# Attention start-up: waits for the second key/query buffer's rope rows, mask rows and zero rows moved into the head loop

A Trainium2 kernel in raw Bass, reviewed for correctness before it was run.

## The reference

~~~python
import math
import jax, jax.numpy as jnp
from jax import lax
import numpy as np
D_MODEL = 1024
BATCH = 1
SEQ = 2048
DEPTH = 1
CHUNK = 64
Q_BLOCK = 128
MLA_HEADS = 8
QK_NOPE_DIM = 64
QK_ROPE_DIM = 32
V_HEAD_DIM = 64
Q_LORA_RANK = 256
KV_LORA_RANK = 128
ROPE_THETA = 10000.0
ATTN_WIDTH = MLA_HEADS * V_HEAD_DIM
CONV_GROUPS = 8
CONV_DIM = D_MODEL // 2
CONV_WIDTH = 3
MIX_WIDTH = ATTN_WIDTH + CONV_DIM
IN_SIZES = (Q_LORA_RANK, KV_LORA_RANK, QK_ROPE_DIM, CONV_DIM, CONV_DIM, CONV_DIM)
IN_COLS = sum(IN_SIZES)
IN_OFFSETS = tuple(int(v) for v in np.cumsum(IN_SIZES)[:-1])
N_GROUPS = 4
EXPERTS_PER_GROUP = 8
N_EXPERTS = N_GROUPS * EXPERTS_PER_GROUP
TOP_K = 2
D_EXPERT = 256
DISPATCH_BLOCK = 128
N_MOD = 6
RMS_EPS = 1e-6
NEG_INF = -1e30
kernel_name = 'hymba_mla_shortconv_hmoe_adaln_block'
def rms_norm(x, g):
    xf = x.astype(jnp.float32)
    y = xf * lax.rsqrt(jnp.mean(xf * xf, axis=-1, keepdims=True) + RMS_EPS)
    return (y * g.astype(jnp.float32)).astype(x.dtype)
def modulate(h, shift, scale):
    return h * (1.0 + scale[:, None, :]) + shift[:, None, :]
def rope_tables(positions):
    inv_freq = 1.0 / (ROPE_THETA ** (jnp.arange(0, QK_ROPE_DIM, 2, dtype=jnp.float32) / QK_ROPE_DIM))
    ang = positions.astype(jnp.float32)[..., None] * inv_freq
    return jnp.cos(ang), jnp.sin(ang)
def apply_rope(x, cos, sin):
    xf = x.astype(jnp.float32)
    x1, x2 = xf[..., : QK_ROPE_DIM // 2], xf[..., QK_ROPE_DIM // 2:]
    return jnp.concatenate([x1 * cos - x2 * sin, x2 * cos + x1 * sin], axis=-1).astype(x.dtype)
def mla_mixer(q_c, kv_c, k_r, positions, q_norm_g, kv_norm_g, w_uq, w_uk, w_uv):
    B, S, _ = q_c.shape
    H, DN, DR, DV = MLA_HEADS, QK_NOPE_DIM, QK_ROPE_DIM, V_HEAD_DIM
    q = (rms_norm(q_c, q_norm_g) @ w_uq).reshape(B, S, H, DN + DR)
    q_nope, q_rope = q[..., :DN], q[..., DN:]
    kv = rms_norm(kv_c, kv_norm_g)
    k_nope = (kv @ w_uk).reshape(B, S, H, DN)
    v = (kv @ w_uv).reshape(B, S, H, DV)
    cos, sin = rope_tables(positions)
    q_rope = apply_rope(q_rope, cos[:, :, None, :], sin[:, :, None, :])
    k_rope = apply_rope(k_r, cos, sin)
    nq = S // Q_BLOCK
    qn_b = q_nope.reshape(B, nq, Q_BLOCK, H, DN).transpose(1, 0, 2, 3, 4)
    qr_b = q_rope.reshape(B, nq, Q_BLOCK, H, DR).transpose(1, 0, 2, 3, 4)
    k_chunk = jnp.arange(S) // CHUNK
    sm_scale = 1.0 / math.sqrt(DN + DR)
    def attend_block(args):
        qn, qr, bi = args
        s = (jnp.einsum('bqhd,bkhd->bhqk', qn, k_nope)
             + jnp.einsum('bqhr,bkr->bhqk', qr, k_rope)).astype(jnp.float32) * sm_scale
        q_chunk = (bi * Q_BLOCK + jnp.arange(Q_BLOCK)) // CHUNK
        allowed = k_chunk[None, :] <= q_chunk[:, None]
        s = jnp.where(allowed[None, None], s, NEG_INF)
        p = jax.nn.softmax(s, axis=-1).astype(v.dtype)
        return jnp.einsum('bhqk,bkhd->bqhd', p, v)
    out = lax.map(attend_block, (qn_b, qr_b, jnp.arange(nq)))
    return out.transpose(1, 0, 2, 3, 4).reshape(B, S, ATTN_WIDTH)
def short_conv_mixer(u, b_gate, c_gate, conv_w, conv_b):
    z = c_gate * u
    rhs = conv_w.reshape(CONV_WIDTH, 1, CONV_DIM).astype(z.dtype)
    zc = lax.conv_general_dilated(z, rhs, window_strides=(1,), padding=[(CONV_WIDTH - 1, 0)],
                                  dimension_numbers=('NWC', 'WIO', 'NWC'),
                                  feature_group_count=CONV_DIM)
    return b_gate * (zc + conv_b)
def hier_moe(h, w_rg, b_rg, w_re, b_re, w_gate, w_up, w_down):
    B, S, D = h.shape
    T = B * S
    hf = h.reshape(T, D)
    g_logits = (hf @ w_rg + b_rg).astype(jnp.float32)
    g_prob = jax.nn.softmax(g_logits, axis=-1)
    g_idx = jnp.argmax(g_logits, axis=-1)
    p_group = jnp.take_along_axis(g_prob, g_idx[:, None], axis=1)[:, 0]
    e_logits = (hf @ w_re + b_re).astype(jnp.float32).reshape(T, N_GROUPS, EXPERTS_PER_GROUP)
    e_sel = jnp.take_along_axis(e_logits, g_idx[:, None, None], axis=1)[:, 0]
    top_v, top_i = lax.top_k(e_sel, TOP_K)
    gates = jax.nn.softmax(top_v, axis=-1) * p_group[:, None]
    expert = g_idx[:, None] * EXPERTS_PER_GROUP + top_i
    A = T * TOP_K
    flat_e = expert.reshape(A)
    flat_tok = jnp.repeat(jnp.arange(T, dtype=jnp.int32), TOP_K)
    flat_w = gates.reshape(A)
    order = jnp.argsort(flat_e)
    se, stok, sw = flat_e[order], flat_tok[order], flat_w[order]
    counts = jnp.bincount(flat_e, length=N_EXPERTS)
    starts = jnp.cumsum(counts) - counts
    padded = (counts + DISPATCH_BLOCK - 1) // DISPATCH_BLOCK * DISPATCH_BLOCK
    pend = jnp.cumsum(padded)
    pstarts = pend - padded
    dest = pstarts[se] + (jnp.arange(A) - starts[se])
    n_blocks = -(-A // DISPATCH_BLOCK) + N_EXPERTS
    R = n_blocks * DISPATCH_BLOCK
    buf_tok = jnp.full((R,), T, dtype=jnp.int32).at[dest].set(stok)
    buf_w = jnp.zeros((R,), jnp.float32).at[dest].set(sw)
    blk_e = jnp.minimum(jnp.searchsorted(pend, jnp.arange(n_blocks) * DISPATCH_BLOCK, side='right'),
                        N_EXPERTS - 1)
    h_pad = jnp.concatenate([hf, jnp.zeros((1, D), hf.dtype)], axis=0)
    def expert_block(args):
        tok, e = args
        xb = h_pad[tok]
        a = jax.nn.silu(xb @ w_gate[e]) * (xb @ w_up[e])
        return a @ w_down[e]
    out = lax.map(expert_block, (buf_tok.reshape(n_blocks, DISPATCH_BLOCK), blk_e))
    out = out.reshape(R, D) * buf_w[:, None].astype(out.dtype)
    y = jnp.zeros((T + 1, D), out.dtype).at[buf_tok].add(out)
    return y[:T].reshape(B, S, D)
def setup_inputs(seed: int = 0) -> dict:
    key = jax.random.key(seed)
    ks = jax.random.split(key, 28)
    L, D = DEPTH, D_MODEL
    f32 = jnp.float32
    def nrm(k, shape, scale):
        return jax.random.normal(k, shape, f32) * scale
    def gain(k, shape):
        return 1.0 + 0.02 * jax.random.normal(k, shape, f32)
    offsets = jax.random.randint(ks[2], (BATCH, 1), 0, 4096, dtype=jnp.int32)
    positions = offsets + jnp.arange(SEQ, dtype=jnp.int32)[None, :]
    return {
        'x': jax.random.normal(ks[0], (BATCH, SEQ, D), f32),
        'c': jax.random.normal(ks[1], (BATCH, D), f32),
        'positions': positions,
        'w_ada': nrm(ks[3], (L, D, N_MOD * D), 0.3 * D ** -0.5),
        'b_ada': nrm(ks[4], (L, N_MOD * D), 0.02),
        'norm1_g': gain(ks[5], (L, D)),
        'w_in': nrm(ks[6], (L, D, IN_COLS), D ** -0.5),
        'q_norm_g': gain(ks[7], (L, Q_LORA_RANK)),
        'kv_norm_g': gain(ks[8], (L, KV_LORA_RANK)),
        'w_uq': nrm(ks[9], (L, Q_LORA_RANK, MLA_HEADS * (QK_NOPE_DIM + QK_ROPE_DIM)), Q_LORA_RANK ** -0.5),
        'w_uk': nrm(ks[10], (L, KV_LORA_RANK, MLA_HEADS * QK_NOPE_DIM), KV_LORA_RANK ** -0.5),
        'w_uv': nrm(ks[11], (L, KV_LORA_RANK, MLA_HEADS * V_HEAD_DIM), KV_LORA_RANK ** -0.5),
        'conv_w': nrm(ks[12], (L, CONV_WIDTH, CONV_DIM), CONV_WIDTH ** -0.5),
        'conv_b': nrm(ks[13], (L, CONV_DIM), 0.02),
        'attn_out_g': gain(ks[14], (L, ATTN_WIDTH)),
        'conv_out_g': gain(ks[15], (L, CONV_DIM)),
        'w_out': nrm(ks[16], (L, MIX_WIDTH, D), MIX_WIDTH ** -0.5),
        'norm2_g': gain(ks[17], (L, D)),
        'w_router_group': nrm(ks[18], (L, D, N_GROUPS), D ** -0.5),
        'b_router_group': nrm(ks[19], (L, N_GROUPS), 0.01),
        'w_router_expert': nrm(ks[20], (L, D, N_EXPERTS), D ** -0.5),
        'b_router_expert': nrm(ks[21], (L, N_EXPERTS), 0.01),
        'w_exp_gate': nrm(ks[22], (L, N_EXPERTS, D, D_EXPERT), D ** -0.5),
        'w_exp_up': nrm(ks[23], (L, N_EXPERTS, D, D_EXPERT), D ** -0.5),
        'w_exp_down': nrm(ks[24], (L, N_EXPERTS, D_EXPERT, D), D_EXPERT ** -0.5),
        'final_g': gain(ks[25], (D,)),
    }
def reference(x, c, positions, w_ada, b_ada, norm1_g, w_in, q_norm_g, kv_norm_g, w_uq, w_uk, w_uv,
              conv_w, conv_b, attn_out_g, conv_out_g, w_out, norm2_g, w_router_group, b_router_group,
              w_router_expert, b_router_expert, w_exp_gate, w_exp_up, w_exp_down, final_g):
    c_act = jax.nn.silu(c)
    for l in range(DEPTH):
        mod = c_act @ w_ada[l] + b_ada[l]
        sh1, sc1, g1, sh2, sc2, g2 = jnp.split(mod, N_MOD, axis=-1)
        h = modulate(rms_norm(x, norm1_g[l]), sh1, sc1)
        proj = h @ w_in[l]
        q_c, kv_c, k_r, u, b_gate, c_gate = jnp.split(proj, IN_OFFSETS, axis=-1)
        attn = mla_mixer(q_c, kv_c, k_r, positions, q_norm_g[l], kv_norm_g[l], w_uq[l], w_uk[l], w_uv[l])
        conv = short_conv_mixer(u, b_gate, c_gate, conv_w[l], conv_b[l])
        mixed = jnp.concatenate([rms_norm(attn, attn_out_g[l]), rms_norm(conv, conv_out_g[l])], axis=-1)
        x = x + g1[:, None, :] * (mixed @ w_out[l])
        h2 = modulate(rms_norm(x, norm2_g[l]), sh2, sc2)
        x = x + g2[:, None, :] * hier_moe(h2, w_router_group[l], b_router_group[l], w_router_expert[l],
                                          b_router_expert[l], w_exp_gate[l], w_exp_up[l], w_exp_down[l])
    return rms_norm(x, final_g)
_drawn_inputs = setup_inputs
def setup_inputs(seed=0):
    import zlib
    import numpy as np
    out = dict(_drawn_inputs(seed))
    spreads = {}
    factors = {'norm1_g': 8.0,
     'q_norm_g': 8.0,
     'kv_norm_g': 8.0,
     'conv_b': 38.903,
     'attn_out_g': 8.0,
     'conv_out_g': 8.0,
     'norm2_g': 8.0,
     'b_router_group': 8.0,
     'b_router_expert': 8.0,
     'final_g': 7.792}
    for name, (base, spread) in spreads.items():
        noise = np.random.default_rng([zlib.crc32(name.encode()), seed]).standard_normal(out[name].shape)
        drawn = base * np.exp(spread * noise) if base else spread * noise
        out[name] = __import__('jax').numpy.asarray(drawn.astype(out[name].dtype))
    for name, factor in factors.items():
        out[name] = (out[name] * factor).astype(out[name].dtype)
    return out
~~~

## The kernel before

This version passed the check below.

Parts that the change does not touch are left out, as marked.

~~~python
import math
from contextlib import ExitStack
import numpy as np
import concourse.bass as bass
from concourse import mybir
P = 128
F32 = mybir.dt.float32
F32R = mybir.dt.float32r
BF16 = mybir.dt.bfloat16
I32 = mybir.dt.int32
ALU = mybir.AluOpType
ACT = mybir.ActivationFunctionType
AX = mybir.AxisListType
D = 1024
KD = D // P
S = 2048
NT = S // P
NG = 4
GT = NT // NG
GW = GT * P
HEADS = 8
NOPE = 64
ROPE = 32
QKD = NOPE + ROPE
VD = 64
QR = 256
KQ = QR // P
KVR = 128
ATTN = HEADS * VD
CONV = 512
NCH = CONV // P
TAPS = 3
NEXP = 32
NGRP = 4
EPG = NEXP // NGRP
FE = 256
KF = FE // P
CAP = 192
CAPB = CAP - P
ROUNDS = -(-S // CAP)
MARKS = 6
EPS = 1e-6
BIG = 1e30
SM = 1.0 / math.sqrt(QKD)
C_ID, C_ONE, C_TRI, C_FOLD = 0, 128, 256, 384
C_FREQ, C_TURN, C_PHASE, C_SIGN, C_PART = 448, 449, 450, 451, 452
C_SLOT, C_EXP, C_GRP, C_RND = 456, 648, 680, 684
C_DUMP = 696
C_ROWS = C_DUMP + NEXP
C_SMALL = C_ROWS
C_ALL = C_ROWS + 1024
R_BADA, R_N1, R_N2, R_AO, R_CO, R_Q, R_KV, R_CW, R_CB, R_ALL = 0, 48, 56, 64, 68, 72, 74, 75, 87, 91
TWO_PI = 2 * math.pi
# ... lines 54 to 57 left out
ROUND = 1.5 * 2**23
PI_IN = 3.1415925
def constants():
# ... lines 61 to 67 left out
    c[64:, C_FREQ] = np.tile(freq, 4)
# ... lines 69 to 110 left out
KR_COL = QR + KVR
U_COL = KR_COL + ROPE
B_COL = U_COL + CONV
C_COL = B_COL + CONV
SLICES = 4 + 3 * NCH
KR_SLICE = 3
SLICE_COL = [0, P, QR, None] + [c + g * P for g in range(NCH) for c in (U_COL, C_COL, B_COL)]
USERS = ["q0", "q1", "kv", "kr", "sumq", "u0", "sumkv", "c0", "fold", "b0"] + [
    f"{c}{g}" for g in range(1, NCH) for c in "ucb"]
SLICE_USER = ["q0", "q1", "kv", "kr"] + [f"{c}{g}" for g in range(NCH) for c in "ucb"]
NU = len(USERS)
ACT_USERS = [u for u in USERS if u in ("q0", "q1", "kv") or u[0] == "u"]
OUT_USERS = [f"b{g}" for g in range(NCH)]
DVE_USERS = [u for u in USERS if u not in ACT_USERS + OUT_USERS]
TURN_AFTER = 5
LATE = 32
LATE_W = 4 * D // LATE
LATE_HALVES = 4 * D // 512
def project(nc, T, st):
    with ExitStack() as ctx:
        sb = lambda name, shape, dt=F32: ctx.enter_context(nc.sbuf_tensor(name, shape, dt))
        sem = lambda name: st["done_sems"].append(ctx.enter_context(nc.semaphore(name))) or st["done_sems"][-1]
        cst, cols, modc, csil, g1row, g2row, fgrow, cs, qn, kvn, KR, mix_dram, mod_dram = (st[k] for k in (
            "cst", "cols", "modc", "csil", "g1row", "g2row", "fgrow", "cs", "qn", "kvn", "KR", "mix_dram", "mod_dram"))
        with ExitStack() as early:
            wada_all = early.enter_context(nc.sbuf_tensor("wada", [P, 2, KD * D], F32))
# ... lines 137 to 153 left out
        bank = ctx.enter_context(nc.psum_tensor("pbank", [P, 8, 512], F32))
# ... lines 155 to 250 left out
        def _(po):
            M = Steps(po, mod_step)
# ... lines 253 to 271 left out
        def _(pe):
# ... lines 273 to 280 left out
            def free_half(n, user):
                U = made(n, user) - 1
                if U >= 4:
                    pe.wait_ge(*read_by((U - 4) // NU, USERS[(U - 4) % NU]))
            def product(n, s):
                S = n * SLICES + s
# ... lines 287 to 333 left out
        def _(ve):
            V = Steps(ve, dve_step)
# ... lines 336 to 470 left out
        def _(act):
            A = Steps(act, silu_done)
# ... lines 473 to 529 left out
                    split_slice(n * SLICES + s + 2)
                    if s == 0:
                        evacuate(n, "q0", qn[:, 0, at(n)], 0)
                    if s == 1:
                        squares(n + 1, (0, 1))
                        evacuate(n, "q1", qn[:, 1, at(n)], 1)
                    if s == 2:
                        act.wait_ge(angle_ready, n + 1)
                        A(act.activation(cs[:, at(n)], cs[:, at(n)], ACT.Sin), sines_done)
                        squares(n + 1, (2, 3))
                        evacuate(n, "kv", kvn[:, at(n)], 2)
                    if s == 3:
                        root_x(n + 1)
                    if s in (4, 7, 10, 13):
                        copy_u(n, (s - 4) // 3)
                    if s == 5:
                        root(n, 0)
                    if s == 6:
                        root(n, 1)
                    if 0 <= s - TURN_AFTER - 1 < KD:
                        copy_in(n + 1, s - TURN_AFTER - 1)
GQ = 4
GROUPS = NT // GQ
STEP_OF = [(g, kt) for g in range(GROUPS) for kt in range(GQ * (g + 1))]
STEPS_HEAD = len(STEP_OF)
CHUNK_OF = [(i, n) for i in range(NT) for n in range(i // GQ + 1)]
assert len(CHUNK_OF) == STEPS_HEAD
AHEAD = 20
LEAD = 1
TILE_END = [CHUNK_OF.index((i, i // GQ)) for i in range(NT)]
SPREAD = [TILE_END[GQ * (g + 1) - 1] + 2 - AHEAD for g in range(GROUPS)]
SPREAD_AT = {m % STEPS_HEAD: (g, m < 0) for g, m in enumerate(SPREAD)}
MAXIMA_AHEAD = sum(c < AHEAD for c in TILE_END)
GROUPS_AHEAD = sum(m < 0 for m in SPREAD)
PART_AT = {2 + 3 * c: c for c in range(8)}
KEYS_AFTER, QUERIES_SPLIT_AFTER, QUERIES_REST_AFTER = 1, 2, 3
V_PARTS = NT // 4
V_AT = [(1, STEPS_HEAD - NT + 4 * (v + 1)) if v < V_PARTS - 1 else (0, 1) for v in range(V_PARTS)]
V_EARLY = V_PARTS - 1
V_EARLY_AFTER, V_EARLY_BANK = (1, 2, 5), (0, 1, 4)
def attend(nc, T, st):
    with ExitStack() as ctx:
        sb = lambda name, shape, dt=F32: ctx.enter_context(nc.sbuf_tensor(name, shape, dt))
        sem = lambda name: ctx.enter_context(nc.semaphore(name))
        cst, cols, cs, qn, kvn, KR, mix_dram = (st[k] for k in (
            "cst", "cols", "cs", "qn", "kvn", "KR", "mix_dram"))
        Qhi, Qlo = sb("Qhi", [P, 2, S], F32R), sb("Qlo", [P, 2, S], F32R)
        Khi, Klo = sb("Khi", [P, 2, S], F32R), sb("Klo", [P, 2, S], F32R)
        VV = sb("VV", [P, NT, 4, VD])
        probs = KR
        qf, turned_q = sb("qf", [P, 2, 512]), sb("turned_q", [P, 512])
        diag, onesr = sb("diag", [P, 2, 512], F32R), sb("onesr", [P, P], F32R)
        rs, on = sb("rs", [VD, 512]), sb("on", [VD, 2, 512])
        wuq, wuk, wuv = (st[k] for k in ("wuq", "wuk", "wuv"))
        wq, wk = sb("wq", [P, 2, KQ, P]), sb("wk", [P, 2, NOPE])
        cmax, nmax = sb("cmax", [P, 2, 4]), sb("nmax", [P, NT])
        bank = ctx.enter_context(nc.psum_tensor("tbank", [P, 8, 512], F32))
        scores, plain, outp, made, spread = bank[:, 0:2], bank[:, 2:4], bank[:, 4:6], bank[:, 6], bank[:, 7]
        rope_ready, rows_act, rows_pool, rope_rest, filled = (sem(n) for n in (
            "rope_ready", "rows_act", "rows_pool", "rope_rest", "filled"))
        weights_ready, made_done, vmade_done, made_dve, v_copied = (sem(n) for n in (
            "weights_ready", "made_done", "vmade_done", "made_dve", "v_copied"))
        ld_rows, exp_done = sem("ld_rows"), sem("exp_done")
        khi_done, qf_ready, qhi_done, qlo_done = (sem(n) for n in ("khi_done", "qf_ready", "qhi_done", "qlo_done"))
        plain_done, plain_read, max_ready, diag_ready, spread_done, neg_copied = (sem(n) for n in (
            "plain_done", "plain_read", "max_ready", "diag_ready", "spread_done", "neg_copied"))
        scores_done, out_done, out_free = (sem(n) for n in ("scores_done", "out_done", "out_free"))
        stored = [sem("on_stored0"), sem("on_stored1")]
        dve_step, passed_pool = sem("dve_step2"), st["passed_pool"]
        block = ctx.enter_context(nc.Block())
        def key_cols(i, n):
            return min(512, (i + 1) * P - n * 512)
        def first_tile(g, kt):
            return max(kt - GQ * g, 0)
        def step_of(ap, m):
            if m == STEPS_HEAD - 1:
                return ap[:, 3 * 512:3 * 512 + P]
            return ap[:, m % 3 * 512 + first_tile(*STEP_OF[m]) * P:(m % 3 + 1) * 512]
        def chunk_at(m):
            return (m + AHEAD) % STEPS_HEAD, m + AHEAD >= STEPS_HEAD
        def maxima_before(m):
            return sum(chunk_at(k)[0] in TILE_END for k in range(m))
        @block.sync
        def _(sp):
            for k in range(2):
                sp.dma_start(qf[QKD:QKD + 1 + GQ, k], T["consts"][QKD:QKD + 1 + GQ, C_ROWS + k * 512:C_ROWS + (k + 1) * 512]
                             ).then_inc(ld_rows, 16)
            sp.sem_inc(stored[0], 16)
            for s in st["done_sems"]:
                sp.sem_clear(s)
            with sp.Fori(0, HEADS // 2) as hp:
                for b in range(2):
                    for g in range(GROUPS):
                        sp.wait_ge(out_free, hp * 2 * GROUPS + (b * GROUPS + g + 2))
                        sp.dma_start(mix_dram[VD * b:VD * (b + 1), bass.ds(hp, 1), g * 512:(g + 1) * 512],
                                     on[:, (g + 1) % 2:(g + 1) % 2 + 1]).then_inc(stored[(g + 1) % 2], 16)
            sp.wait_ge(stored[0], 16 * (HEADS * GROUPS // 2 + 1))
            sp.wait_ge(stored[1], 16 * HEADS * GROUPS // 2)
        @block.tensor
        def _(pe):
            def make(c, b):
                n = c // 2
                if c % 2 == 0:
                    ins = pe.matmul(made[0:NOPE], wk[:, b], kvn[:, n * 512:(n + 1) * 512], start=True, stop=True)
                else:
                    for k in range(KQ):
                        ins = pe.matmul(made, wq[:, b, k], qn[:, k, n * 512:(n + 1) * 512],
                                        start=k == 0, stop=k == KQ - 1)
                ins.then_inc(made_done, 1)
            def make_values(v, pair, out=made):
                for j in range(4):
                    t = v * 4 + j
                    ins = pe.matmul(out[:, j * P:(j + 1) * P], kvn[:, t * P:(t + 1) * P],
                                    wuv[:, bass.ds(pair * 2 * VD, 2 * VD)], start=True, stop=True)
                ins.then_inc(vmade_done, 1)
            def plain_scores(chunk, b, seq):
                i, n = CHUNK_OF[chunk]
                w = key_cols(i, n)
                if not (isinstance(seq, int) and seq < 2):
                    pe.wait_ge(plain_read, seq - 1)
                pe.matmul(plain[:, chunk % 2, 0:w], Qhi[0:QKD, b, i * P:(i + 1) * P],
                          Khi[0:QKD, b, n * 512:n * 512 + w], start=True, stop=True).then_inc(plain_done, 1)
            def spread_maxima(g, head):
                pe.wait_ge(diag_ready, head * NT + GQ * (g + 1))
                if not (isinstance(head, int) and g == 0):
                    pe.wait_ge(neg_copied, head * GROUPS + g)
                pe.matmul(spread, onesr[:], diag[:, g % 2], start=True, stop=True).then_inc(spread_done, 1)
            pe.wait_ge(weights_ready, 1)
            for n in range(4):
                pe.matmul(bank[0:NOPE, n], wk[:, 0], kvn[:, n * 512:(n + 1) * 512], start=True, stop=True
                          ).then_inc(made_done, 1)
            for n in range(4):
                for k in range(KQ):
                    ins = pe.matmul(bank[:, 4 + n], wq[:, 0, k], qn[:, k, n * 512:(n + 1) * 512],
                                    start=k == 0, stop=k == KQ - 1)
                ins.then_inc(made_done, 1)
            for v in range(V_EARLY):
                pe.wait_ge(made_dve, V_EARLY_AFTER[v])
                make_values(v, 0, bank[:, V_EARLY_BANK[v]])
            pe.wait_ge(made_dve, 8)
            pe.wait_ge(qlo_done, 4)
            pe.wait_ge(rope_ready, 1)
            for chunk in range(AHEAD):
                plain_scores(chunk, 0, chunk)
                if chunk - AHEAD in SPREAD:
                    spread_maxima(SPREAD.index(chunk - AHEAD), 0)
            def score(m, b, head):
                g, kt = STEP_OF[m]
                j = first_tile(g, kt)
                out = scores[:, m % 2, j * P:512]
                q = slice(g * 512 + j * P, (g + 1) * 512)
                k = slice(kt * P, (kt + 1) * P)
                if kt == 0:
                    pe.wait_ge(neg_copied, head * GROUPS + (g + 1))
                if not (isinstance(head, int) and m < 2):
                    pe.wait_ge(exp_done, head * STEPS_HEAD + (m - 1))
                every = QKD + 1 + (GQ if kt >= GQ * g else 0)
                pe.matmul(out, Khi[0:every, b, k], Qhi[0:every, b, q], start=True, stop=False)
                pe.matmul(out, Klo[0:QKD + 1, b, k], Qhi[0:QKD + 1, b, q], start=False, stop=False)
                pe.matmul(out, Khi[0:QKD + 1, b, k], Qlo[0:QKD + 1, b, q], start=False, stop=True
                          ).then_inc(scores_done, 1)
            pe.wait_ge(rows_act, 16)
            pe.wait_ge(rows_pool, 4)
            pe.wait_ge(rope_rest, 2)
            pe.wait_ge(filled, 2)
            pe.wait_ge(v_copied, V_EARLY)
            for m in range(LEAD):
                score(m, 0, 0)
            with pe.Fori(0, HEADS // 2) as hp:
                for b in range(2):
                    head = hp * 2 + b
                    nxt = hp * 2 + (b + 1)
                    def value(m):
                        g, kt = STEP_OF[m]
                        pe.wait_ge(exp_done, hp * 2 * STEPS_HEAD + (b * STEPS_HEAD + m + 1))
                        if kt == 0:
                            pe.wait_ge(out_free, head * GROUPS + g)
                        if b == 0 and m == 0:
                            pe.wait_ge(v_copied, hp * V_PARTS + V_EARLY)
                        if b == 0 and (g, kt) == (GROUPS - 1, 4 * V_EARLY):
                            pe.wait_ge(v_copied, hp * V_PARTS + V_PARTS)
                        j = first_tile(g, kt)
                        out = outp[:, g % 2, j * P:512]
                        last = kt == GQ * (g + 1) - 1
                        ins = pe.matmul(out, VV[:, kt, 2 * b:2 * b + 2].rearrange("p c d -> p (c d)"),
                                        step_of(probs, m), start=kt == 0, stop=last)
                        if last:
                            ins.then_inc(out_done, 1)
                    for m in range(STEPS_HEAD):
                        if m + LEAD < STEPS_HEAD:
                            score(m + LEAD, b, head)
                        else:
                            score(m + LEAD - STEPS_HEAD, 1 - b, nxt)
                        chunk, ahead = chunk_at(m)
                        i, n = CHUNK_OF[chunk]
                        if i % GQ == 0 and n == 0:
                            pe.wait_ge(qlo_done, (nxt if ahead else head) * 4 + (i // GQ + 1))
                        plain_scores(chunk, 1 - b if ahead else b, hp * 2 * STEPS_HEAD + (b * STEPS_HEAD + AHEAD + m))
                        if m in PART_AT:
                            c = PART_AT[m]
                            if c == 0:
                                pe.wait_ge(weights_ready, nxt + 1)
                                if b == 0:
                                    pe.wait_ge(v_copied, hp * V_PARTS + V_PARTS)
                                else:
                                    pe.wait_ge(made_dve, nxt * 8)
                            else:
                                pe.wait_ge(made_dve, nxt * 8 + c)
                            make(c, 1 - b)
                        if (b, m) in V_AT:
                            v = V_AT.index((b, m))
                            if v == 0:
                                pe.wait_ge(made_dve, nxt * 8 + 8)
                            else:
                                pe.wait_ge(v_copied, hp * V_PARTS + (v if b == 0 else V_PARTS + v))
                            make_values(v, hp + b)
                        value(m)
                        if m in SPREAD_AT:
                            g, ahead = SPREAD_AT[m]
                            spread_maxima(g, nxt if ahead else head)
        @block.vector
        def _(ve):
            W = Steps(ve, dve_step)
            def weights(b, head):
                h = ROPE // 2
                at = head * QKD
                W(ve.tensor_copy(wq[:, b, :, 0:QKD], wuq[:, :, bass.ds(at, QKD)]))
                W(ve.tensor_copy(wq[:, b, :, QKD:QKD + h], wuq[:, :, bass.ds(at + (NOPE + h), h)]))
                W(ve.tensor_copy(wq[:, b, :, QKD + h:P], wuq[:, :, bass.ds(at + NOPE, h)]))
                W(ve.tensor_copy(wk[:, b], wuk[:, bass.ds(head * NOPE, NOPE)]), weights_ready)
            def part(c, b, head):
                n = c // 2
                at = slice(n * 512, (n + 1) * 512)
                if c % 2 == 0:
                    ve.wait_ge(khi_done, head * 4 + (n + 1))
                    W(ve.tensor_tensor(Klo[0:NOPE, b, at], made[0:NOPE], Khi[0:NOPE, b, at].bitcast(F32),
                                       ALU.subtract), made_dve)
                else:
                    ve.wait_ge(made_done, head * 8 + (c + 1))
                    ve.wait_ge(qlo_done, head * 4 + max(n - 1, 0))
                    W.wait()
                    W(ve.tensor_tensor(qf[0:QKD, n % 2], made[0:QKD], cs[0:QKD, at], ALU.mult))
                    W(ve.tensor_tensor(turned_q[NOPE:QKD], made[QKD:P], cs[QKD:P, at], ALU.mult), made_dve)
                    W.wait()
                    W(ve.tensor_tensor(qf[NOPE:QKD, n % 2], qf[NOPE:QKD, n % 2], turned_q[NOPE:QKD], ALU.add),
                      qf_ready)
            def maximum(chunk, seq):
                i, n = CHUNK_OF[chunk]
                last = chunk == TILE_END[i]
                w = key_cols(i, n)
                ve.wait_ge(plain_done, seq + 1)
                if last:
                    W(ve.memset(plain[0:64, chunk % 2, w - 64:w], -BIG))
                    W.wait()
                W(ve.tensor_reduce(cmax[:, i % 2, n:n + 1], plain[:, chunk % 2, 0:w], AX.X, ALU.max), plain_read)
                if last:
                    W.wait()
                    W(ve.tensor_reduce(nmax[:, i:i + 1], cmax[:, i % 2, 0:n + 1], AX.X, ALU.max, negate=True),
                      max_ready)
            def divide(r, g, head):
                if r == 0:
                    ve.wait_ge(out_done, head * GROUPS + (g + 1))
                    W.wait()
                W(ve.reciprocal(rs[:, r * P:(r + 1) * P], outp[VD:P, g % 2, r * P:(r + 1) * P]))
                if r == 3:
                    p = (g + 1) % 2
                    ve.wait_ge(stored[p], (head * 2 + (g + 1) // 2) * 16)
                    W.wait()
                    W(ve.tensor_tensor(on[:, p], outp[0:VD, g % 2], rs[:], ALU.mult), out_free)
            weights(0, 0)
            W(ve.tensor_copy(onesr[:], cst[:, C_ONE:C_ONE + P]))
            for n in range(4):
                at = slice(n * 512, (n + 1) * 512)
                ve.wait_ge(khi_done, n + 1)
                W(ve.tensor_tensor(Klo[0:NOPE, 0, at], bank[0:NOPE, n], Khi[0:NOPE, 0, at].bitcast(F32),
                                   ALU.subtract), made_dve)
            for n in range(4):
                at = slice(n * 512, (n + 1) * 512)
                ve.wait_ge(made_done, 4 + n + 1)
                ve.wait_ge(qlo_done, max(n - 1, 0))
                W.wait()
                W(ve.tensor_tensor(qf[0:QKD, n % 2], bank[0:QKD, 4 + n], cs[0:QKD, at], ALU.mult))
                W(ve.tensor_tensor(turned_q[NOPE:QKD], bank[QKD:P, 4 + n], cs[QKD:P, at], ALU.mult), made_dve)
                W.wait()
                W(ve.tensor_tensor(qf[NOPE:QKD, n % 2], qf[NOPE:QKD, n % 2], turned_q[NOPE:QKD], ALU.add),
                  qf_ready)
            W.wait()
            W(ve.memset(outp[:, 1], 1.0))
            for b in range(2):
                ve.wait_ge(rope_ready, b + 1)
                W(ve.tensor_tensor(Klo[NOPE:QKD, b], KR[NOPE:QKD], Khi[NOPE:QKD, b].bitcast(F32), ALU.subtract), rope_rest)
            W.wait()
            for chunk in range(AHEAD):
                maximum(chunk, chunk)
            W.wait()
            with ve.Fori(0, HEADS // 2) as hp:
                W.enter(hp, {dve_step: 2 * (3 + 4 + NT + GROUPS * 4), weights_ready: 2, made_dve: 16, qf_ready: 8,
                             plain_read: 2 * STEPS_HEAD, max_ready: 2 * NT, out_free: 2 * GROUPS})
                for b in range(2):
                    for m in range(STEPS_HEAD):
                        g, kt = STEP_OF[m]
                        maximum(chunk_at(m)[0], hp * 2 * STEPS_HEAD + (b * STEPS_HEAD + AHEAD + m))
                        if m == 0:
                            W.wait()
                            weights(1 - b, hp * 2 + (b + 1))
                        if PART_AT.get(m - KEYS_AFTER, 1) % 2 == 0:
                            part(PART_AT[m - KEYS_AFTER], 1 - b, hp * 2 + (b + 1))
                        if PART_AT.get(m, 0) % 2:
                            part(PART_AT[m], 1 - b, hp * 2 + (b + 1))
                        if kt < 4:
                            if g:
                                divide(kt, g - 1, hp * 2 + b)
                            else:
                                divide(kt, GROUPS - 1, hp * 2 + (b - 1))
                    if b == 0:
                        W.wait()
                W.leave(HEADS // 2)
            for r in range(4):
                divide(r, GROUPS - 1, HEADS - 1)
        @block.scalar
        def _(act):
            A = Steps(act, exp_done)
            def part(c, b, head):
                n = c // 2
                at = slice(n * 512, (n + 1) * 512)
                if c % 2 == 0:
                    act.wait_ge(made_done, head * 8 + (c + 1))
                    A(act.activation(Khi[0:NOPE, b, at], made[0:NOPE], ACT.Copy), khi_done)
                else:
                    act.wait_ge(qf_ready, head * 4 + (n + 1))
                    A(act.activation(Qhi[0:QKD, b, at], qf[0:QKD, n % 2], ACT.Copy), qhi_done)
            def copy_values(v, pair, src=made):
                act.wait_ge(vmade_done, pair * V_PARTS + (v + 1))
                A(act.activation(VV[:, v * 4:(v + 1) * 4, 0::2],
                                 src.rearrange("p (t c d) -> p t c d", c=2, d=VD), ACT.Copy), v_copied)
            def copy_maxima(g, b, head):
                act.wait_ge(spread_done, head * GROUPS + (g + 1))
                A(act.activation(Qhi[QKD:QKD + 1, b, g * 512:(g + 1) * 512], spread[QKD:QKD + 1], ACT.Copy),
                  neg_copied)
            below = slice(QKD, QKD + 1 + GQ)
            def rope(b):
                A(act.activation(Khi[NOPE:QKD, b], KR[NOPE:QKD], ACT.Copy), rope_ready)
            def mask_rows(b, g):
                for k, parts in enumerate((Khi, Qhi)):
                    A(act.activation(parts[below, b, g * 512:(g + 1) * 512], qf[below, k], ACT.Copy), rows_act)
            rope(0)
            for n in range(4):
                at = slice(n * 512, (n + 1) * 512)
                act.wait_ge(made_done, n + 1)
                A(act.activation(Khi[0:NOPE, 0, at], bank[0:NOPE, n], ACT.Copy), khi_done)
            act.wait_ge(ld_rows, 32)
            for n in range(4):
                part(2 * n + 1, 0, 0)
                if n < V_EARLY:
                    copy_values(n, 0, bank[:, V_EARLY_BANK[n]])
                mask_rows(0, n)
            rope(1)
            for g in range(GROUPS_AHEAD):
                copy_maxima(g, 0, 0)
            for n in range(4):
                mask_rows(1, n)
            with act.Fori(0, HEADS // 2) as hp:
                for b in range(2):
                    for m in range(STEPS_HEAD):
                        g, kt = STEP_OF[m]
                        j = first_tile(g, kt)
                        act.wait_ge(scores_done, hp * 2 * STEPS_HEAD + (b * STEPS_HEAD + m + 1))
                        A(act.activation(step_of(probs, m), scores[:, m % 2, j * P:512], ACT.Exp), exp_done)
                        if PART_AT.get(m - KEYS_AFTER, 1) % 2 == 0:
                            part(PART_AT[m - KEYS_AFTER], 1 - b, hp * 2 + (b + 1))
                        if PART_AT.get(m - QUERIES_SPLIT_AFTER, 0) % 2:
                            part(PART_AT[m - QUERIES_SPLIT_AFTER], 1 - b, hp * 2 + (b + 1))
                        if (b, m - 1) in V_AT:
                            copy_values(V_AT.index((b, m - 1)), hp + b)
                        if m - 1 in SPREAD_AT:
                            g, ahead = SPREAD_AT[m - 1]
                            copy_maxima(g, 1 - b if ahead else b, hp * 2 + (b + ahead))
        @block.gpsimd
        def _(po):
            def rest(n, b, head):
                at = slice(n * 512, (n + 1) * 512)
                hold(po, qhi_done, head * 4 + (n + 1), passed_pool)
                po.tensor_tensor(Qlo[0:QKD, b, at], qf[0:QKD, n % 2], Qhi[0:QKD, b, at].bitcast(F32), ALU.subtract
                                 ).then_inc(qlo_done, 1)
            def diagonal(i, head):
                hold(po, max_ready, head * NT + (i + 1), passed_pool)
                po.tensor_scalar(diag[:, i // GQ % 2, i % GQ * P:(i % GQ + 1) * P], cst[:, C_ID:C_ID + P],
                                 nmax[:, i:i + 1], None, ALU.mult).then_inc(diag_ready, 1)
            zero = cst[QKD:QKD + 1, C_ID:C_ID + 1].to_broadcast([1, S])
            for b in range(2):
                for k, lows in enumerate((Klo, Qlo)):
                    po.tensor_scalar(lows[QKD:QKD + 1, b], zero, 0.0, None, ALU.mult).then_inc(rows_pool, 1)
                    po.wait_ge(rows_pool, 2 * b + k + 1)
                if b == 0:
                    for k in (1, 3):
                        po.memset(VV[:, :, k], 1.0).then_inc(filled, 1)
                        po.wait_ge(filled, k // 2 + 1)
                    for n in range(4):
                        rest(n, 0, 0)
                    po.wait_ge(qlo_done, 4)
            for i in range(MAXIMA_AHEAD):
                diagonal(i, 0)
            with po.Fori(0, HEADS // 2) as hp:
                for b in range(2):
                    for m in range(STEPS_HEAD):
                        chunk, ahead = chunk_at(m)
                        if chunk in TILE_END:
                            diagonal(TILE_END.index(chunk), hp * 2 + (b + ahead))
                        if PART_AT.get(m - QUERIES_REST_AFTER, 0) % 2:
                            rest(PART_AT[m - QUERIES_REST_AFTER] // 2, 1 - b, hp * 2 + (b + 1))
def mix(nc, T, st):
    with ExitStack() as ctx:
        sb = lambda name, shape, dt=F32: ctx.enter_context(nc.sbuf_tensor(name, shape, dt))
        sem = lambda name: ctx.enter_context(nc.semaphore(name))
        cst, cols, modc, g1row, g2row, logits, mix_dram, mod_dram, x2_dram, xs_dram = (st[k] for k in (
            "cst", "cols", "modc", "g1row", "g2row", "logits", "mix_dram", "mod_dram", "x2_dram", "xs_dram"))
        macc = sb("macc_all", [P, LATE_HALVES, 512])
        NR = NGRP + NEXP
        wout = sb("wout", [P, 2 * NCH, D])
        whi, wlo = sb("whi", [P, 2 * NCH, D], F32R), sb("wlo", [P, 2 * NCH, D], F32R)
        mhi, mlo = sb("mhi", [P, 2, 2 * NCH, P], F32R), sb("mlo", [P, 2, 2 * NCH, P], F32R)
        wr, wrs = sb("wr", [P, KD, NR]), sb("wrs", [P, KD, NR])
        shift = sb("shift", [P, KD, P])
        rbias = sb("rbias", [P, NR])
        xin, mixed = sb("xin", [P, 2, D]), sb("mixed", [P, 2, 2 * NCH, P])
        sq, sqs = sb("sq", [P, 2 * NCH, P]), sb("sqs", [P, 2, P])
        junk = sb("junk", [P, D])
        x2, xs, xT = sb("x2", [P, 2, D]), sb("xs", [P, 2, D]), sb("xT", [P, 2, KD, P])
        mstat, xstat = sb("mstat", [P, 2, 2, 2]), sb("xstat", [P, 2, 3])
        bank = ctx.enter_context(nc.psum_tensor("mbank", [P, 8, 512], F32))
        sums, logit_bank, turn = bank[:, 0, 0:2], bank[:, 1, 0:NR], bank[:, 2:4]
        product = [bank[:, 4:6], bank[:, 6:8]]
        ld_wout, ld_r, ld_macc = [sem("ld_wout0"), sem("ld_wout1")], sem("ld_r"), [sem(f"ld_macc{n}") for n in range(3)]
        mod_summed, mod_read = sem("mod_summed"), sem("mod_read")
        ld_xin, ld_mixed = [sem("ld_xin0"), sem("ld_xin1")], [sem("ld_mixed0"), sem("ld_mixed1")]
        st_x2, st_xs = [sem("st_x20"), sem("st_x21")], [sem("st_xs0"), sem("st_xs1")]
        folded, whi_ready, wlo_even, wlo_odd = (
            sem(n) for n in ("folded", "whi_ready", "wlo_even", "wlo_odd"))
        shift_ready, rbias_done = sem("shift_ready"), sem("rbias_done")
        m_squared, m_reduced, m_summed, m_mean, m_inverse, m_scale = (sem(n) for n in (
            "m_squared", "m_reduced", "m_summed", "m_mean", "m_inverse", "m_scale"))
        mhi_ready, mlo_ready = sem("mhi_ready"), sem("mlo_ready")
        attn_done, conv_done, attn_added, x2_ready, x2_squared, x2_scale, xs_ready = (sem(n) for n in (
            "attn_done", "conv_done", "attn_added", "x2_ready", "x2_squared", "x2_scale", "xs_ready"))
        x2_step = sem("x2_step")
        x_turned, x_copied, routed, logit_ready = (sem(n) for n in ("x_turned", "x_copied", "routed", "logit_ready"))
        passed, passed_pool = st["passed"], st["passed_pool"]
        block = ctx.enter_context(nc.Block())
        x_rows = T["x"].rearrange("b s d -> (b s) d")
        def tiles(eng, step):
            step(0, 0)
            step(1, 1)
            with eng.Fori(0, (NT - 4) // 2) as i:
                for b in range(2):
                    step(i * 2 + (2 + b), b)
            step(NT - 2, 0)
# ... lines 986 to 1227 left out
def route(nc, T, st):
    with ExitStack() as ctx:
        sb = lambda name, shape, dt=F32: ctx.enter_context(nc.sbuf_tensor(name, shape, dt))
        sem = lambda name: ctx.enter_context(nc.semaphore(name))
# ... lines 1232 to 1243 left out
        bank = ctx.enter_context(nc.psum_tensor("rbank", [P, 2, 512], F32))
# ... lines 1245 to 1253 left out
        def _(ve):
            V = Steps(ve, dve_step)
# ... lines 1256 to 1258 left out
            G, E = logits[:, :, 0:NGRP], logits[:, :, NGRP:]
# ... lines 1260 to 1332 left out
def experts(nc, T, st):
    with ExitStack() as ctx:
        sb = lambda name, shape, dt=F32: ctx.enter_context(nc.sbuf_tensor(name, shape, dt))
        sem = lambda name: ctx.enter_context(nc.semaphore(name))
        cst, modc, rank, marks, rounds, xs_dram, x2_dram, g2row = (st[k] for k in (
            "cst", "modc", "rank", "marks", "rounds", "xs_dram", "x2_dram", "g2row"))
        PAIRS = NEXP // 2
# ... lines 1340 to 1356 left out
        bank = ctx.enter_context(nc.psum_tensor("ebank", [P, 8, 512], F32))
# ... lines 1358 to 1370 left out
        TABLE_STEPS = 13
# ... lines 1372 to 1672 left out
def combine(nc, T, st, out):
    with ExitStack() as ctx:
        sb = lambda name, shape, dt=F32: ctx.enter_context(nc.sbuf_tensor(name, shape, dt))
        sem = lambda name: ctx.enter_context(nc.semaphore(name))
        fgrow, x2_dram = st["fgrow"], st["x2_dram"]
        NL, NR = NT // 2, 4
# ... lines 1679 to 1727 left out
def program(nc, T, out):
    with ExitStack() as whole:
        def tensor(scope, side=None):
            return lambda name, shape, dt=F32: scope.enter_context(nc.sbuf_tensor(name, shape, dt, side=side))
        keep = tensor(whole)
        scratch = lambda name, shape: nc.dram_tensor(name, shape, F32, kind="Internal").ap()
# ... lines 1734 to 1738 left out
        st["passed"], st["passed_pool"] = (whole.enter_context(nc.semaphore(n)) for n in ("passed", "passed_pool"))
# ... lines 1740 to 1754 left out
_INS = ["x", "c", "positions", "w_ada", "b_ada", "norm1_g", "w_in", "q_norm_g", "kv_norm_g", "w_uq", "w_uk", "w_uv",
        "conv_w", "conv_b", "attn_out_g", "conv_out_g", "w_out", "norm2_g", "w_router_group", "b_router_group",
        "w_router_expert", "b_router_expert", "w_exp_gate", "w_exp_up", "w_exp_down", "final_g"]
def kernel(**inputs):
# ... lines 1759 to 1763 left out
    T = {n[3:]: nc.dram_tensor(n, a.shape, mybir.dt.from_np(a.dtype), kind="ExternalInput").ap()
         for n, a in arrays.items()}
    out = nc.dram_tensor("out", [1, S, D], F32, kind="ExternalOutput").ap()
# ... lines 1767 to 1770 left out
~~~

## The change

The attention phase keeps two buffers of split keys and queries, one for even heads and one for odd heads. Only buffer 0 is needed for the first head, so the tensor engine now waits for buffer 0's mask rows, zero rows and low rope part before its first score. The full counts are awaited at step 2 of the first head, before anything uses buffer 1. The vector engine computes buffer 1's low rope part after the look-ahead maxima, so those maxima and the first scores can begin sooner.

~~~diff
--- before.py
+++ after.py
@@ -687,11 +687,11 @@
                 pe.matmul(out, Khi[0:every, b, k], Qhi[0:every, b, q], start=True, stop=False)
                 pe.matmul(out, Klo[0:QKD + 1, b, k], Qhi[0:QKD + 1, b, q], start=False, stop=False)
                 pe.matmul(out, Khi[0:QKD + 1, b, k], Qlo[0:QKD + 1, b, q], start=False, stop=True
                           ).then_inc(scores_done, 1)
-            pe.wait_ge(rows_act, 16)
-            pe.wait_ge(rows_pool, 4)
-            pe.wait_ge(rope_rest, 2)
+            pe.wait_ge(rows_act, 8)
+            pe.wait_ge(rows_pool, 2)
+            pe.wait_ge(rope_rest, 1)
             pe.wait_ge(filled, 2)
             pe.wait_ge(v_copied, V_EARLY)
             for m in range(LEAD):
                 score(m, 0, 0)
@@ -729,8 +729,11 @@
                             c = PART_AT[m]
                             if c == 0:
                                 pe.wait_ge(weights_ready, nxt + 1)
                                 if b == 0:
+                                    pe.wait_ge(rows_act, 16)
+                                    pe.wait_ge(rows_pool, 4)
+                                    pe.wait_ge(rope_rest, 2)
                                     pe.wait_ge(v_copied, hp * V_PARTS + V_PARTS)
                                 else:
                                     pe.wait_ge(made_dve, nxt * 8)
                             else:
@@ -814,14 +817,16 @@
                 W(ve.tensor_tensor(qf[NOPE:QKD, n % 2], qf[NOPE:QKD, n % 2], turned_q[NOPE:QKD], ALU.add),
                   qf_ready)
             W.wait()
             W(ve.memset(outp[:, 1], 1.0))
-            for b in range(2):
+            def rope_low(b):
                 ve.wait_ge(rope_ready, b + 1)
                 W(ve.tensor_tensor(Klo[NOPE:QKD, b], KR[NOPE:QKD], Khi[NOPE:QKD, b].bitcast(F32), ALU.subtract), rope_rest)
+            rope_low(0)
             W.wait()
             for chunk in range(AHEAD):
                 maximum(chunk, chunk)
+            rope_low(1)
             W.wait()
             with ve.Fori(0, HEADS // 2) as hp:
                 W.enter(hp, {dve_step: 2 * (3 + 4 + NT + GROUPS * 4), weights_ready: 2, made_dve: 16, qf_ready: 8,
                              plain_read: 2 * STEPS_HEAD, max_ready: 2 * NT, out_free: 2 * GROUPS})
~~~

## The check

The check is the build for the chip, then a run in the instruction-level simulator with its race detector on. The run must end, and the outputs must be finite and agree with the reference within bounds. The ways it can end:

A. it passes
B. a data race: two accesses to the same memory (SBUF, PSUM or DRAM) that nothing orders, a PSUM bank conflict among them
C. a semaphore race: a wait that different increments can meet, or an increment or clear that is not ordered with a wait and can change what the wait sees
D. deadlock or hang: instructions wait on each other for ever, whether the build finds the cycle, the simulator stops, or the run times out
E. NaN or inf turns up in an output or on the way
F. wrong values: finite, but they differ from the reference by more than the check allows
G. a read of memory that was never written or still holds another tile's data, or an access out of bounds
H. the build refuses the kernel: no space, an operand or instruction that the hardware rules do not allow, or a check of the builder such as low-precision accumulation
I. the chip stops the program with an error

## The review, before the run

**KR and the probabilities (highest risk).** `probs = KR` makes the rope keys and the softmax probabilities one SBUF tensor. The scalar engine writes it in `act.activation(step_of(probs, m), ..., ACT.Exp)`. For m = 0, 1, 2 that covers all partitions of columns 0:512, 512:1024 and 1024:1536. The vector engine reads `KR[NOPE:QKD]`, partitions 64 to 95 over all 2048 columns, in `rope_low(b)`. Every exponential must therefore follow both reads.

Before the change, `pe.wait_ge(rope_rest, 2)` preceded the first `score`. The exponentials wait on `scores_done`, so both KR reads came first. That wait also protected the reuse of KR, beyond making Klo of buffer 1 ready.

After the change, the tensor engine asks only for `rope_rest` 1 before `score(0, 0, 0)`. `rope_low(1)` now sits after `maximum(19)`. The other possible orderings are these:
- `plain_scores(19)` waits `plain_read` 18, so the vector engine has finished the reduce of chunk 17. Chunks 18 and 19 and `rope_low(1)` may still be ahead of it.
- `score(0)` waits `neg_copied` 1. That needs the maxima of tiles 0 to 3, which are chunks 0 to 3.
- `spread_maxima(1)` at chunk 13 needs `diag_ready` 8, which reaches back only to chunk 11.
- `rows_act`, `rows_pool`, `filled` and `v_copied` come from the scalar and Pool engines and do not depend on the second `rope_low`.
- Before its loop the scalar engine runs `rope(1)`, two `copy_maxima` and `mask_rows(1, n)`. None of them waits on `rope_rest`.

So exp(0) has no ordering against `rope_low(1)`. The loop does not repair this. At m = 0, `score(1)` comes first and `plain_scores` (seq 20) waits `plain_read` 19. At m = 1, `score(2)` precedes seq 21, which waits for 20. At m = 2, `score(3)` precedes the wait for 21 and the new `rope_rest` 2. Exponentials 0 to 2 at least can be issued while the vector engine reads KR.

The window is real. By the Trainium skill's VectorE page, an fp32 `tensor_tensor` over 2048 columns runs at one element per cycle and takes about 2.3 µs. Two 512-wide reduces stand before it. Three score matmuls and a 512-wide exponential are comparable or shorter. If an exponential lands first, `Klo[64:96, 1]` becomes a probability minus Khi. Those rows are written once and used by every odd head.

**Buffer 1 readiness.** Its first plain score is at b = 0, m = 20 and its first full score at m = 39. The waits for `rows_act` 16, `rows_pool` 4 and `rope_rest` 2 stand at m = 2, so Klo, Qlo and the mask rows are ready. Safe.

**Counts.** `mask_rows(0, n)` gives 4 × 2 = 8, and both buffers give 16. Pool gives 2, then 4. `rope_rest` gives 1, then 2. The constant waits repeat in each trip and stay satisfied. Safe.

**Deadlock.** `rope_low(1)` waits `rope_ready` 2, from `rope(1)` on the scalar engine before its loop. That follows parts and value copies which do not depend on `rope_low(1)`. `maximum(18)` and `maximum(19)` need plain scores the tensor engine issues before its loop. No cycle.

**Buffer 0.** Its Klo rope rows, mask rows and zero rows are awaited before `score(0)`. The plain scores use only Khi and Qhi rows 0 to 95, under `rope_ready` 1. Safe.

**PSUM.** Banks and their waits are unchanged. The memset of `outp[:, 1]` still precedes `rope_low(0)`, so `rope_rest` 1 still follows it.

**Shapes, partitions and numerics.** The operands of `rope_low` are the same, and both SBUF inputs start at partition 64. Nothing new here.

The place that deserves the least trust is `rope_low(1)` after the maxima, reading KR when the first exponentials may already be overwriting it.

A 4%, B 88%, C 1%, D 2%, E 1%, F 3%, G 1%, H 0%, I 0%.
Forecast: B.

## The result

The version failed with a data race.

~~~text
RaceCondition: Single-core race (core 0)
WRITE(KR) without proper synchronization with prior op READ(KR) which is DVE instruction #404, but this WRITE is only synchronized with DVE instructions through #400.
Prior Instruction I-6053 : DVE TensorTensor wait:S[rope_ready]>=2 out=[dt.float32r@Klo_set+264192:[[4096, 32], [1, 2048]]] in=[dt.float32@KR_set+131072:[[2048, 32], [1, 2048]], dt.float32@Khi_set+264192:[[4096, 32], [1, 2048]]] op=AluOpType.subtract  update:S[rope_rest]++1
Current Instruction I-7077 : ACT Activation wait:S[scores_done]>=R[Activation_tmp_7074] out=[dt.float32@KR_set:[[2048, 128], [1, 512]]] in=[dt.float32@tbank_set:[[4096, 128], [1, 512]], 0, 1, 0] func=ActivationFunctionType.Exp  update:S[exp_done]++1
~~~

## The repair

A later version passed the same check. Against the failing version:

~~~diff
--- before.py
+++ after.py
@@ -570,19 +570,19 @@
 def attend(nc, T, st):
     with ExitStack() as ctx:
         sb = lambda name, shape, dt=F32: ctx.enter_context(nc.sbuf_tensor(name, shape, dt))
         sem = lambda name: ctx.enter_context(nc.semaphore(name))
         cst, cols, cs, qn, kvn, KR, mix_dram = (st[k] for k in (
             "cst", "cols", "cs", "qn", "kvn", "KR", "mix_dram"))
         Qhi, Qlo = sb("Qhi", [P, 2, S], F32R), sb("Qlo", [P, 2, S], F32R)
         Khi, Klo = sb("Khi", [P, 2, S], F32R), sb("Klo", [P, 2, S], F32R)
         VV = sb("VV", [P, NT, 4, VD])
-        probs = KR
+        probs = sb("probs", [P, 4 * 512])
         qf, turned_q = sb("qf", [P, 2, 512]), sb("turned_q", [P, 512])
         diag, onesr = sb("diag", [P, 2, 512], F32R), sb("onesr", [P, P], F32R)
         rs, on = sb("rs", [VD, 512]), sb("on", [VD, 2, 512])
         wuq, wuk, wuv = (st[k] for k in ("wuq", "wuk", "wuv"))
         wq, wk = sb("wq", [P, 2, KQ, P]), sb("wk", [P, 2, NOPE])
         cmax, nmax = sb("cmax", [P, 2, 4]), sb("nmax", [P, NT])
         bank = ctx.enter_context(nc.psum_tensor("tbank", [P, 8, 512], F32))
         scores, plain, outp, made, spread = bank[:, 0:2], bank[:, 2:4], bank[:, 4:6], bank[:, 6], bank[:, 7]
         rope_ready, rows_act, rows_pool, rope_rest, filled = (sem(n) for n in (
~~~

## Why

**The two accesses.** `probs = KR` gives one SBUF tensor two uses. In `rope_low(b)` the vector engine reads `KR[NOPE:QKD]`. The scalar engine writes the same tensor through `act.activation(step_of(probs, m), ..., ACT.Exp)`.

The tool's addresses identify the instructions. `KR_set+131072` is 64 × 2048, which is partition 64, column 0. `Klo_set+264192` is 64 × 4096 + 2048, which is partition 64 of buffer 1. The read is therefore `rope_low(1)`. The write covers 128 partitions and columns 0:512, with its source at the start of `tbank`. `exp(0)` has this shape in its first trip with b = 0. Later steps have the same operands (6, 12 and so on), but their scores follow the new `rope_rest` wait at step 2. The overlap is partitions 64 to 95, columns 0:512.

**What ordered them before.** `pe.wait_ge(rope_rest, 2)` stood ahead of `score(0, 0, 0)`, and the exponentials wait on `scores_done`. That wait made Klo ready and also guaranteed that KR had been read before it was reused.

**What is left after the change.** The wait asks for 1, and `rope_low(1)` moves behind the twenty look-ahead maxima. The latest vector work that `score(0)` depends on comes through `plain_scores(19)`, which waits for `plain_read` 18, the reduce of chunk 17.

Chunk 17 ends tile 9, since tiles 0–3, 4–7 and 8–9 take 4, 8 and 6 chunks. The vector instructions after its first reduce are:
1. the `nmax` reduce of tile 9;
2. the reduce of chunk 18;
3. the reduce of chunk 19;
4. `rope_low(1)`.

If the chunk 17 reduce is #400, `rope_low(1)` is #404. This agrees with the message, provided that waits take no numbers of their own. The printed instructions do carry their waits as fields.

The other waits reach back no further than that: `neg_copied` 1, `diag_ready`, the scalar engine's rows and copies, and Pool's rows.

**More than one exponential.** `score(1)` comes before seq 20. `score(2)` follows seq 20 (#402). `score(3)` follows seq 21 (#403) and stands before the new `rope_rest` 2 wait. Exponentials 0 to 3 all lack the ordering, and `score(4)` is the first behind it.

**Repair.** The one changed line is `probs = sb("probs", [P, 4 * 512])`. The exponentials now write their own tensor, so the printed attention code no longer writes KR. The write-after-read conflict is gone, which is a cure and not a silenced check. The size matches the old KR rows, and `step_of` reaches only column 1664. The cost is 8 KiB per partition, which the passing build shows to fit. The delayed waits stay as they were. They served buffer 1's readiness, and that part was never at fault.

Restoring `rope_rest` 2 ahead of the first score, with the rest of the change kept, would also order the pair (not run).

**Not settled.** The message shows missing ordering. It does not show that the exponential actually ran first, and no output values are printed.

## On a chip

The hazard would exist on a chip: the Trainium skill's architecture page says the engines run in parallel and synchronise only through semaphores, and no semaphore covers this pair. If an early exponential wrote first, `Klo[NOPE:QKD, 1]` would hold a probability minus Khi in the columns it wrote, and the code writes those rows only once for all odd heads, so the odd heads' scores would be computed from wrong keys. Whether the timing lets that happen is not shown by any run.

## The review in hindsight

The review was right on cause and letter. The deciding step was to treat `probs = KR` as a second reason for the old wait: "That wait also protected the reuse of KR, beyond making Klo of buffer 1 ready." It then followed `score(0)` back through `plain_read` 18 and found that `rope_low(1)` lay beyond it, which the tool's #400 and #404 confirm.

One flaw is in the timing argument. "The window is real" rests on comparing `rope_low(1)` and two reduces with three matmuls and one exponential. It leaves out the scalar engine's own work before `exp(0)`: the two `copy_maxima` and the eight activations of `mask_rows(1, n)`, which the same review lists a few lines earlier. Those may delay the write, so the overlap in time was not established. The forecast did not need it, because the missing order alone decides the letter.

Its list of what lies between chunk 17's reduce and `rope_low(1)` also omits tile 9's `nmax` reduce. Its "0 to 2 at least" is a correct lower bound, and the exact set is 0 to 3. Its column ranges for steps 1 and 2 are too wide: `step_of` gives 640:1024 and 1280:1536.

## What to carry to other kernels

Before a wait is lowered or moved, list everything it ordered, including later writes into a buffer that an earlier instruction still reads. When a tensor has a second name, as in `probs = KR`, follow the accesses under both names. Moving a read later needs a check of each later writer's chain of semaphores back to that read. Giving the second use its own storage removes that constraint where space allows, but the new tensor's own reads and writes still need to be ordered.
